# Two conditioned layers of feed-forward, retention and convolution mixing, feed-forward

A Trainium2 kernel in Tile, and a series of changes to it. Each change is traced through the code, then its result is given.

The kernel runs a two-layer trunk over 576 token columns, 512 prompt and 64 sample, in two halves of 288. Weights other than the `ada` ones arrive through `nc.sync` in three `raw` buffers; `pump` loads them in key order and splits each into `hi` tiles on ScalarE and `lo` tiles on VectorE, so that `three` can form an almost full-precision product from three TensorE matmuls. Normalised and modulated activations stand in `hh` and `hl`, written chunk by chunk by `mods` for prompt columns and several chunks at a time by `mod_sample` for sample columns. Conditioning values come from `ada_unit` and `ada_done`, and background work such as `retention` is written as generators whose pieces are placed between the main steps. Dependencies between tile accesses order the engines, and pools with fixed buffer counts per tag decide when a new tile may be written.

## The inputs

The reference program's inputs, by name, type and shape:

~~~text
x_prompt: float32 [1, 512, 1024]
x_sample: float32 [8, 8, 1024]
c_prompt: float32 [1, 1024]
c_sample: float32 [8, 1024]
state_ret: float32 [2, 8, 8, 64, 128]
state_conf: float32 [2, 8, 30, 512]
state_sconv: float32 [2, 8, 2, 512]
w_ada: float32 [2, 1024, 9216]
b_ada: float32 [2, 9216]
g_ffn1: float32 [2, 1024]
w1_a: float32 [2, 1024, 2816]
w3_a: float32 [2, 1024, 2816]
w2_a: float32 [2, 2816, 1024]
g_mix: float32 [2, 1024]
w_in: float32 [2, 1024, 8704]
b_gate: float32 [2, 3072]
ret_gn_g: float32 [2, 1024]
w_ret_out: float32 [2, 1024, 1024]
conf_conv_w: float32 [2, 31, 512]
conf_conv_b: float32 [2, 512]
conf_ln_g: float32 [2, 512]
conf_ln_b: float32 [2, 512]
w_conf_out: float32 [2, 512, 1024]
sc_conv_w: float32 [2, 3, 512]
w_sc_out: float32 [2, 512, 1024]
w_o: float32 [2, 1024, 1024]
g_ffn2: float32 [2, 1024]
w1_b: float32 [2, 1024, 2816]
w3_b: float32 [2, 1024, 2816]
w2_b: float32 [2, 2816, 1024]
g_final: float32 [1024]
~~~

## The kernel

This version passes the check below. Parts that the changes do not touch are left out, as marked.

~~~python
from collections import deque
import numpy as np
import concourse.bass as bass
import concourse.tile as tile
from concourse import mybir
F32 = mybir.dt.float32
F32R = mybir.dt.float32r
I32 = mybir.dt.int32
AF = mybir.ActivationFunctionType
ALU = mybir.AluOpType
PSUM = bass.MemoryType.PSUM
L, D, S, NB, TS = 2, 1024, 512, 8, 8
H, DK, DV = 8, 64, 128
FT = 22
GROUPS = ((0, 6), (6, 8), (14, 8))
HB = 288
NT = 576
NP1 = S - HB
KC = 31
RAW, WB, AHEAD, ADA = 3, 5, 4, 12
POOLK = ((3, 6), (1, 3, 5, 7))
AT = 2
TAPS = 3, 2, 4
SLOTS, TEMPS = 38, 12
V_ADA, V_G1, V_GM, V_G2, V_BG, V_GN, V_CW, V_CB, V_LG, V_LB, V_SW = np.cumsum(
    [0, 72, 8, 8, 8, 24, 8, 124, 4, 4, 4]).tolist()
NV = V_SW + 12
SH1, SC1, GT1, SH2, SC2, GT2, SH3, SC3, GT3 = range(9)
C_MASK, C_SMASK, C_QT, C_KD, C_KDS, C_CD, C_BM, C_BM2, C_ID = np.cumsum(
    [0, 1024, 256, 512, 8, 8, 4, 64, 8]).tolist()
NC = C_ID + 128
T_Q, T_K, T_G, T_CA, T_CB, T_SB, T_SC, T_SX, T_GL = 0, 4, 8, 16, 20, 24, 28, 32, 36
def go(g, n):
    for _ in range(n):
        next(g, None)
def whole(g):
    while True:
        try:
            next(g)
        except StopIteration as e:
            return e.value
class Trunk:
    def __init__(self, nc, tc, d, o, ctx):
        self.nc, self.tc, self.d, self.o = nc, tc, d, o
        pool = lambda name, **k: ctx.enter_context(tc.tile_pool(name=name, **k))
        self.cp = pool("const", bufs=1)
        self.wp = pool("weights", bufs=1)
        self.sp = pool("slots", bufs=SLOTS)
        self.tp = pool("temps", bufs=TEMPS)
        self.pp = pool("psum", bufs=1, space=PSUM)
        self.dp = pool("dram", bufs=1, space=bass.MemoryType.DRAM)
        self.n = 0
        self.steps = []
        self.spare = set()
        self.bg = deque()
        self.rate, self.taps = 1, 3
        self.later = []
        self.hold = True
        self.ada_sb = None
    def name(self, s):
        self.n += 1
        return f"{s}{self.n}"
    def slot(self, shape, dt=F32, what="s"):
        return self.sp.tile(shape, dt, tag="s", name=self.name(what))
    def temp(self, shape, dt=F32, what="t"):
        return self.tp.tile(shape, dt, tag="t", name=self.name(what))
    def lin(self, n=512):
        return self.pp.tile([128, n], F32, tag="lin", bufs=5, name=self.name("pl"))
    def mis(self, n=512):
        return self.pp.tile([128, n], F32, tag="mis", bufs=3, name=self.name("pm"))
    def source(self, key):
        kind, l, *r = key
        a = self.d[kind][l]
        if kind in ("w2a", "w2b"):
            m, g = r
            f, n = GROUPS[g]
            return a[m][:, f * 128:(f + n) * 128], n * 128
        for i in r:
            a = a[i]
        return a, 1024
    def start(self):
        self.keys = [k for ks, _ in self.steps for k in ks]
        self.at = {k: i for i, k in enumerate(self.keys)}
        assert len(self.at) == len(self.keys)
        self.order = np.cumsum([k[0] not in ("ada", "do") for k in self.keys]).tolist()
        self.raw, self.late, self.split = deque(), deque(), {}
        self.n_dma = self.held = self.whole = self.live = self.cur = 0
    def rest(self):
        while self.late:
            lo, t, hi = self.late.popleft()
            self.nc.vector.tensor_sub(lo, t, hi.bitcast(F32))
    def pump(self, later=False):
        nc = self.nc
        while True:
            went = False
            if self.n_dma < len(self.keys) and self.keys[self.n_dma][0] == "do":
                getattr(self, self.keys[self.n_dma][1])()
                self.n_dma += 1
                went = True
            elif self.n_dma < len(self.keys) and self.keys[self.n_dma][0] == "ada":
                if self.whole < ADA and self.n_dma <= self.cur + 2 * ADA:
                    key = self.keys[self.n_dma]
                    self.split[key] = self.slot([128, 512], what="ada")
                    nc.sync.dma_start(self.split[key], self.source(key)[0])
                    self.n_dma += 1
                    self.whole += 1
                    went = True
            elif self.n_dma < len(self.keys) and self.held < RAW:
                src, n = self.source(self.keys[self.n_dma])
                t = self.wp.tile([128, 1024], F32, tag="raw", bufs=RAW, name=self.name("raw"))
                nc.sync.dma_start(t[:, :n], src)
                self.raw.append((self.n_dma, t, n))
                self.n_dma += 1
                self.held += 1
                went = True
            if self.raw and not self.hold and self.order[self.raw[0][0]] <= self.order[self.cur] + AHEAD:
                key = self.keys[self.raw[0][0]]
                spare = key in self.spare
                if spare or self.live < WB:
                    _, t, n = self.raw.popleft()
                    if spare:
                        w = [[self.slot([128, 512], F32R, "w") for _ in range(2)] for _ in range(2)]
                    else:
                        w = [[self.wp.tile([128, 1024], F32R, tag=x, bufs=WB, name=self.name(x))] for x in ("hi", "lo")]
                        self.live += 1
                    for i, (hi, lo) in enumerate(zip(*w)):
                        c = slice(512 * i, 512 * i + (512 if spare else n))
                        m = c.stop - c.start
                        nc.scalar.copy(hi[:, :m], t[:, c])
                        self.late.append((lo[:, :m], t[:, c], hi[:, :m]))
                    if not later:
                        self.rest()
                    self.split[key] = w
                    self.held -= 1
                    went = True
            if not went:
                return
    def use(self, key, later=False):
        self.cur = max(self.cur, self.at[key])
        self.pump(later)
        return self.split[key]
    def free(self, key):
        if key[0] == "ada":
            self.whole -= 1
        elif key not in self.spare:
            self.live -= 1
        del self.split[key]
    def tick(self):
        self.pump()
        self.ada_done()
        later, self.later = self.later, []
        for fn in later:
            fn()
        for _ in range(self.rate):
            if not self.bg:
                return
            try:
# ... lines 158 to 160 left out
    def drain(self):
        while self.bg:
            try:
                next(self.bg[0])
            except StopIteration:
                self.bg.popleft()
    def three(self, ps, w, kk, x, half, first, last):
        mm = self.nc.tensor.matmul
        i, at = divmod(kk, 8 // len(w[0]))
        hi, lo = w[0][i], w[1][i]
        c = slice(at * 128, (at + 1) * 128)
        t = slice(half * HB, (half + 1) * HB)
        mm(ps[:, :HB], hi[:, c], x[0][:, t], start=first, stop=False)
        mm(ps[:, :HB], hi[:, c], x[1][:, t], start=False, stop=False)
        mm(ps[:, :HB], lo[:, c], x[0][:, t], start=False, stop=last)
    def run(self, w, xs, half, k0=0, at=None, hook=None):
        ps = self.lin(HB)
        for i, x in enumerate(xs):
            self.three(ps, w, k0 + i, x, half, i == 0, i == len(xs) - 1)
            if i == at:
                hook()
        return ps
    def split_act(self, hi, lo, src, bias=None):
        nc = self.nc
        nc.scalar.copy(hi, src)
        nc.vector.tensor_sub(lo, src, hi.bitcast(F32))
    def setup(self):
        nc, cp, d = self.nc, self.cp, self.d
        self.cc = cp.tile([128, C_ID], F32, name="cc")
        self.vec = cp.tile([128, L * NV + 8], F32, name="vec")
        self.ones = cp.tile([128, 128], F32, name="ones")
        self.one512 = cp.tile([128, 128], F32, name="one512")
        self.cs = cp.tile([128, 8, 32], F32, name="cs")
        self.hh = cp.tile([128, 8, NT], F32R, name="hh")
        self.hl = cp.tile([128, 8, NT], F32R, name="hl")
        self.ada = [cp.tile([128, 72, 9], F32, name=f"ada{l}") for l in range(L)]
        self.h = [(self.hh[:, k], self.hl[:, k]) for k in range(8)]
        c = self.temp([128, 72])
        nc.sync.dma_start(c, d["c"])
        nc.gpsimd.memset(self.cs, 0.0)
        nc.gpsimd.memset(self.ones, 1.0)
        nc.gpsimd.memset(self.one512, 1.0 / 512)
# ... lines 203 to 208 left out
        self.ident = cp.tile([128, 128], F32, name="ident")
        nc.gpsimd.dma_start(self.vec, d["vec"])
        nc.gpsimd.dma_start(self.ident, d["const"][:, C_ID:C_ID + 128])
        nc.scalar.activation(self.cs[:, :, 0:9], c[:].rearrange("p (k n) -> p k n", n=9), AF.Silu)
    def more_x(self):
        self.nc.sync.dma_start(self.xs, self.d["xs"])
        for k in range(8):
            self.nc.sync.dma_start(self.x[k][:, HB:], self.d["x"][k][:, HB:])
    def v(self, l, at, n):
        return self.vec[:, l * NV + at:l * NV + at + n]
    def ada_unit(self, l, b, k):
        nc = self.nc
        if k == 0:
            self.ada_done()
            self.ps_ada = self.mis(256)
        for i in range(2):
            key = ("ada", l, b, k, i)
            w = self.use(key)
            c, r = k // 4, 2 * (k % 4) + i
            for j in range(4):
                nc.tensor.matmul(self.ps_ada[32 * j:32 * j + 32, 128 * c:128 * c + 128], self.cs[:, r],
                                 w[:, 128 * j:128 * j + 128], start=(r == 0), stop=(r == 7))
            self.free(key)
        if k == 7:
            self.ada_sb = l, b, self.temp([128, 256])
            nc.vector.tensor_copy(self.ada_sb[2], self.ps_ada)
    def ada_done(self):
        if not self.ada_sb:
            return
        nc = self.nc
        l, b, sb = self.ada_sb
        self.ada_sb = None
        pt = self.mis(256)
        for j in range(2):
            nc.tensor.transpose(pt[:, j * 128:(j + 1) * 128], sb[:, j * 128:(j + 1) * 128], self.ident)
        pv = pt[:].rearrange("p (h j r) -> p j h r", h=2, j=4)
        for s, k, i, n in (((SH1, 4 * b, 0, 4), (SC1, 4 * b, 4, 4)) if b < 2 else ((b, 0, 0, 8),)):
            at = 8 * s + k
            out = self.ada[l][:, at:at + n, :]
            bias = self.v(l, V_ADA + at, n)
            nc.vector.tensor_add(out.rearrange("p (j h) c -> p j h c", h=2), pv[:, i // 2:(i + n) // 2, :, 0:9],
                                 bias.rearrange("p (j h) -> p j h", h=2)[:, :, :, None]
                                 .broadcast_to([128, n // 2, 2, 9]))
            if s in (SC1, SC2, SC3):
                g = self.v(l, {SC1: V_G1, SC2: V_GM, SC3: V_G2}[s] + k, n)
                nc.vector.scalar_tensor_tensor(out, out, 1.0, g[:, :, None].broadcast_to([128, n, 9]),
                                               ALU.add, ALU.mult)
            elif s in (GT1, GT3):
                nc.vector.tensor_scalar_mul(out, out, 0.5)
    def rsqrt(self, v, n):
# ... lines 259 to 263 left out
        nc.vector.tensor_scalar(y.bitcast(I32), v.bitcast(I32), 1, None, ALU.logical_shift_right)
        yield
        nc.vector.tensor_scalar(y.bitcast(I32), y.bitcast(I32), -1, 0x5F3759DF, ALU.mult, ALU.add)
        yield
        for _ in range(3):
# ... lines 269 to 274 left out
        return y
    def stats(self, ssq, half, n, eps):
        nc = self.nc
        ps = self.mis(8)
        for j in range(3):
            a = half * HB + 96 * j
            nc.tensor.matmul(ps[:96, j:j + 1], ssq[:, a:a + 96], self.ones[:, 0:1], start=True, stop=True)
        yield
        v = self.temp([128, 3])
        nc.vector.tensor_scalar(v[:96], ps[:96, 0:3], 1.0 / n, eps, ALU.mult, ALU.add)
        yield
        y = yield from self.rsqrt(v[:96], 3)
        dg = self.temp([128, 3, 96])
        nc.vector.tensor_mul(dg[:96], self.ident[:96, None, 0:96].broadcast_to([96, 3, 96]),
                             y[:, :, None].broadcast_to([96, 3, 96]))
        return dg
    def spread(self, dg):
        ps = self.mis(HB)
        for j in range(3):
            self.nc.tensor.matmul(ps[:, 96 * j:96 * j + 96], self.ones[:96, :], dg[:96, j],
                                  start=True, stop=True)
        return ps
    def new_norm(self):
        self.ssq = self.slot([128, NT], what="ssq")
    def square(self, m, half, pool=False):
        nc = self.nc
        out = self.ssq[:, half * HB:(half + 1) * HB]
        to = out if m == 0 else self.temp([128, HB])[:]
        for a, b, x in ((0, HB, self.x[m][:, :HB]),) if half == 0 else (
                (0, NP1, self.x[m][:, HB:]), (NP1, HB, self.xs[:, m])):
            if pool:
                nc.gpsimd.tensor_mul(to[:, a:b], x, x)
            else:
                nc.scalar.activation(to[:, a:b], x, AF.Square)
        add = (nc.gpsimd if pool else nc.vector).tensor_add
        return (lambda: add(out, out, to)) if m else (lambda: None)
    def mods(self, l, sh, ps, half, early=False):
        nc = self.nc
        a = self.ada[l]
        n = HB if half == 0 else NP1
        c = slice(half * HB, half * HB + n)
        def halves(k, t):
            s = a[:, 8 * sh + k, 0:1]
            hi = self.hh[:, k, c]
            nc.scalar.activation(hi, t, AF.Identity, bias=s)
            if k not in POOLK[half]:
                nc.vector.scalar_tensor_tensor(self.hl[:, k, c], t, s, hi.bitcast(F32), ALU.add, ALU.subtract)
            else:
                z = self.temp([128, HB])[:, :n]
                nc.scalar.activation(z, t, AF.Identity, bias=s)
                nc.gpsimd.tensor_sub(self.hl[:, k, c], z, hi.bitcast(F32))
        before = None
        for k in range(8):
            t = self.temp([128, HB])[:, :n]
            g = a[:, 8 * (sh + 1) + k, 0:1]
            nc.vector.scalar_tensor_tensor(t, self.x[k][:, c], g, ps[:, :n], ALU.mult, ALU.mult)
            if before:
                halves(*before)
            before = k, t
            if k == 3 and early:
                halves(*before)
                before = None
            if k < 7:
                yield
        halves(*before)
        yield
    def mod_sample(self, l, sh, ps, k0=0, n=8):
        nc = self.nc
        a = self.ada[l]
        r = self.temp([128, 64])
        nc.scalar.copy(r, ps[:, NP1:HB])
        t = self.slot([128, n, 64])
        nc.gpsimd.tensor_mul(t, self.xs[:, k0:k0 + n], r[:, None, :].broadcast_to([128, n, 64]))
        tv = t[:].rearrange("p k (b t) -> p k b t", b=8)
        bc = lambda s: a[:, 8 * s + k0:8 * s + k0 + n, 1:9][:, :, :, None].broadcast_to([128, n, 8, 8])
        nc.gpsimd.tensor_mul(tv, tv, bc(sh + 1))
        nc.gpsimd.tensor_add(tv, tv, bc(sh))
        def finish():
            hi = self.hh[:, k0:k0 + n, S:]
            nc.scalar.copy(hi, t)
            nc.gpsimd.tensor_sub(self.hl[:, k0:k0 + n, S:], t, hi.bitcast(F32))
        return finish
    def end(self, keys, xs, post, last):
        ws = [self.use(k) for k in keys]
        for k, w in zip(keys, ws):
            post(k, 0, self.run(w, xs, 0))
        st = {}
        def stats():
            st["d"] = whole(self.stats(self.ssq, 0, D, 1e-6))
        def spread():
            st["g"] = last(self.spread(st["d"]))
            go(st["g"], 2)
        for i, (k, w) in enumerate(zip(keys, ws)):
            ps = self.run(w, xs, 1, 0, {0: 4, 1: 6}.get(i), {0: stats, 1: spread}.get(i))
            self.free(k)
            if i == 2:
                go(st["g"], 2)
            elif i == 3:
                go(st["g"], 1)
            add = post(k, 1, ps, False)
            if i == 0:
                self.pump(True)
            elif i < 3:
                go(st["g"], 1)
            add()
            if i == 3:
                go(st["g"], 1)
            self.rest()
    def outer(self, ws, half, hooks={}):
        ps = [self.lin(HB) for _ in ws]
        for k in range(8):
            for w, p in zip(ws, ps):
                self.three(p, w, k, self.h[k], half, k == 0, k == 7)
            if k in hooks:
                hooks[k]()
        return ps
    def begin(self, l, sh, pairs, post):
        st = {}
        def stats():
            st["d"] = whole(self.stats(self.ssq, 1, D, 1e-6))
        def spread():
            pr = self.spread(st["d"])
            st["s"] = self.mod_sample(l, sh, pr)
            st["g"] = self.mods(l, sh, pr, 1)
            go(st["g"], 2)
        more = lambda: go(st["g"], 2)
        ws = [self.use(k, True) for k in pairs[0]]
        ps = self.outer(ws, 0, {3: stats, 4: self.rest, 7: spread})
        more()
        post(pairs[0], 0, ps)
        st["s"]()
        ws = [self.use(k) for k in pairs[1]]
        ps = self.outer(ws, 0, {1: more, 3: more})
        post(pairs[1], 0, ps)
        for pair in pairs:
            ps = self.outer([self.use(k) for k in pair], 1)
            for k in pair:
                self.free(k)
            self.pump()
            post(pair, 1, ps)
    def row(self, dg):
        r = self.temp([128, HB])
        self.nc.scalar.copy(r, self.spread(dg))
        return r
    def first_unit(self, u):
        if u[2] == 0:
            self.new_norm()
            for k in range(8):
                self.square(k, 0)()
        elif u[2] == 7:
            self.adds = [self.square(k, 1) for k in range(8)]
        self.ada_unit(*u)
        if u[2] == 3:
            self.dg = whole(self.stats(self.ssq, 0, D, 1e-6))
        elif u[2] == 5:
            self.r0 = self.row(self.dg)
        elif u[2] == 7:
            for add in self.adds[:4]:
                add()
    def begin_first(self, l, sh, pair, post):
        st = {}
        def stats():
            st["d"] = yield from self.stats(self.ssq, 1, D, 1e-6)
        for add in self.adds[4:]:
            add()
        g0, s1 = self.mods(l, sh, self.r0, 0, True), stats()
        self.hold = False
        ws = [self.use(k, True) for k in pair]
        self.hold = True
        for _ in range(4):
            go(s1, 4)
            go(g0, 1)
        self.rest()
        ps = [[self.lin(HB) for _ in ws] for _ in range(2)]
        def products(half, k0):
            for k in range(k0, k0 + 4):
                for w, p in zip(ws, ps[half]):
                    self.three(p, w, k, self.h[k], half, k == 0, k == 7)
        for k in range(2):
            self.ada_unit(0, 1, k)
        r1 = self.row(st["d"])
        finish = self.mod_sample(l, sh, r1, 0, 4)
        g1 = self.mods(l, sh, r1, 1, True)
        go(g1, 4)
        finish()
        products(0, 0)
        for k in range(2, 6):
            self.ada_unit(0, 1, k)
        products(1, 0)
        for k in range(6, 8):
            self.ada_unit(0, 1, k)
        self.ada_done()
        self.hold = False
        finish = self.mod_sample(l, sh, r1, 4, 4)
        go(g0, 4)
        go(g1, 4)
        finish()
        for half in range(2):
            products(half, 4)
        for half in range(2):
            post(pair, half, ps[half])
        for k in pair:
            self.free(k)
    def residual(self, l, gate, final):
        def post(key, half, ps, now=True):
            nc = self.nc
            m = key[2]
            a = self.ada[l]
            g = a[:, 8 * gate + m, 0:1]
            if half == 0:
                x = self.x[m][:, :HB]
                nc.vector.scalar_tensor_tensor(x, ps[:, :HB], g, x, ALU.mult, ALU.add)
            else:
                x = self.x[m][:, HB:]
                nc.vector.scalar_tensor_tensor(x, ps[:, :NP1], g, x, ALU.mult, ALU.add)
                t = self.temp([128, 8, 8])
                gs = a[:, 8 * gate + m, 1:9]
                nc.vector.tensor_mul(t, ps[:, NP1:HB].rearrange("p (b t) -> p b t", b=8),
                                     gs[:, :, None].broadcast_to([128, 8, 8]))
                xs = self.xs[:, m]
                nc.gpsimd.tensor_add(xs, xs, t[:].rearrange("p b t -> p (b t)"))
            add = self.square(m, half, not now and m < 7) if final else lambda: None
            if now:
                add()
            return add
        return post
    def ffn(self, l, ab, sh, fill, first, last):
        w1, w3, w2 = "w1" + ab, "w3" + ab, "w2" + ab
        fill = deque(fill)
        g = {}
        def post(pair, half, ps):
            nc = self.nc
            f = pair[0][2]
            if half == 0:
                g[f] = (self.slot([128, NT], F32R, "ghi"), self.slot([128, NT], F32R, "glo"))
            c = slice(half * HB, (half + 1) * HB)
            s = self.temp([128, HB])
            nc.scalar.activation(s, ps[0][:, :HB], AF.Silu)
            nc.vector.tensor_mul(s, s, ps[1][:, :HB])
            self.split_act(g[f][0][:, c], g[f][1][:, c], s[:])
        def add_fill(n):
            for _ in range(min(n, len(fill))):
                u = fill.popleft()
                self.steps.append(([("ada", *u, i) for i in range(2)], lambda u=u: self.ada_unit(*u)))
# ... lines 519 to 521 left out
        def opening():
            if first:
                self.begin_first(l, sh, pairs[0], post)
            else:
                self.begin(l, sh, pairs[:2], post)
        def pair_step(pair):
            ws = [self.use(k) for k in pair]
            for half in range(2):
                ps = []
                for w, k in zip(ws, pair):
                    ps.append(self.run(w, self.h, half))
                    if half == 1:
                        self.free(k)
                    self.tick()
                post(pair, half, ps)
# ... lines 537 to 571 left out
    def mixer(self, l, last):
# ... lines 573 to 605 left out
        def qk_post(pair, half, ps):
            t = pair[0][2]
            rot((t % 4) // 2, "q" if t < 4 else "k", half, ps)
        def qk_keys(g):
            return [[win(T_Q + 2 * g), win(T_Q + 2 * g + 1)], [win(T_K + 2 * g), win(T_K + 2 * g + 1)]]
        def qk0():
            self.taps = TAPS[0]
            self.cos, self.sin = self.slot([128, NT]), self.slot([128, NT])
            nc.sync.dma_start(self.cos, d["cos"])
            nc.sync.dma_start(self.sin, d["sin"])
            self.begin(l, SH2, qk_keys(0), qk_post)
            self.xd = self.dp.tile([8, 128, S], F32, tag="xd", bufs=2, name=self.name("xd"))
            for k in range(8):
                nc.gpsimd.dma_start(self.xd[k], self.x[k])
            self.x = None
        def pair_step(pair, post):
            ws = [self.use(k) for k in pair]
            for half in range(2):
                ps = []
                for w, k in zip(ws, pair):
                    ps.append(self.run(w, self.h, half))
                    if half == 1:
                        self.free(k)
                    self.tick()
                post(pair, half, ps)
# ... lines 631 to 749 left out
        def branch_steps(which, n, ms=range(8)):
            for m in ms:
                if which == "r":
                    keys = [("wro", l, m), win(T_GL + 8 * n + m)]
                else:
                    b = {"s": "wso", "c": "wco"}[which]
                    keys = ([(b, l, m // 2)] if m % 2 == 0 else []) + [win(T_GL + 8 * n + m)]
                st.append((keys, lambda m=m: branch(which, n, m)))
            if 7 in ms:
                st.append(([], lambda: pr.pop(which)))
# ... lines 760 to 903 left out
        def reload():
            self.x = []
            for k in range(8):
                t = self.slot([128, S], what="x")
                nc.gpsimd.dma_start(t, self.xd[k])
                self.x.append(t)
            self.new_norm()
# ... lines 911 to 928 left out
    def finish_retention(self):
        while 0 not in self.on or 1 not in self.on:
            try:
                next(self.bg[0])
            except StopIteration:
                self.bg.popleft()
    def retention(self, l, g, q, k, v):
# ... lines 936 to 939 left out
        s0, s0t = {}, {}
        def load(j):
            s0[j], s0t[j] = self.slot([128, 512], what="s0"), self.slot([128, 512], what="s0t")
            nc.sync.dma_start(s0[j], d["s0"][l, 4 * g + j])
            nc.sync.dma_start(s0t[j], d["s0t"][l, 4 * g + j])
# ... lines 945 to 957 left out
        mv = self.cp.tile([128, 18, 2], F32, tag="mv", bufs=2, name=self.name("mv"))
        def head_stats(on, n, at):
            for i in range(n):
                b = self.temp([128, 6])
                nc.vector.bn_stats(b, on[:, 128 * i:128 * i + 128])
                nc.vector.bn_aggr(mv[:, at + i], b)
        on = []
        state = None
        for c in range(4):
# ... lines 967 to 980 left out
            kd = self.temp([128, 4, 64])
            nc.vector.tensor_mul(kd, pk[:].rearrange("p (h d) -> p h d", h=4),
                                 cc[:, C_KD + 4 * g:C_KD + 4 * g + 4][:, :, None].broadcast_to([128, 4, 64]))
            yield
            po = []
            for par in range(2):
                pm = self.mis(256)
                for p in range(2):
                    e = slice(128 * p, 128 * p + 128)
                    j = 2 * p + par
                    mm(pm[:, e], sc[:, par, e], v[c][:, 128 * j:128 * j + 128], start=True, stop=(c == 0))
                    if c:
                        mm(pm[:, e], qd[p][rows(par), t], state[rows(par), e], start=False, stop=True)
                po.append(pm)
            pu = self.mis(256)
            for p in range(2):
                for par in range(2):
                    j = 2 * p + par
                    mm(pu[rows(par), 128 * p:128 * p + 128], kd[:, j], v[c][:, 128 * j:128 * j + 128],
                       start=True, stop=True)
            ot = self.slot([128, 512], what="on")
            for par in range(2):
                nc.scalar.copy(ot[:, 256 * par:256 * par + 256], po[par])
            new = self.temp([128, 256])
            if c == 0:
                nc.scalar.copy(new, pu)
            else:
                for p in range(2):
                    e = slice(128 * p, 128 * p + 128)
                    nc.vector.scalar_tensor_tensor(new[:, e], state[:, e],
                                                   cc[:, C_CD + 2 * g + p:C_CD + 2 * g + p + 1],
                                                   pu[:, e], ALU.mult, ALU.add)
            state = new
            head_stats(ot, 4, 4 * c)
            on.append(ot)
            if c == 3:
                load(0)
            yield
        for p in range(2):
            nc.gpsimd.dma_start(o["retp"][l, 4 * g + 2 * p:4 * g + 2 * p + 2].rearrange("h d e -> (h d) e"),
                                state[:, 128 * p:128 * p + 128])
        pk = self.mis(256)
        for p in range(2):
            nc.tensor.transpose(pk[:64, 128 * p:128 * p + 128], k[p][:, S:], self.ident)
        ps = self.mis(128)
        for p in range(2):
            for par in range(2):
                mm(ps[rows(par), 64 * p:64 * p + 64], k[p][rows(par), S:], q[p][rows(par), S:], start=True, stop=True)
        kd = self.temp([128, 4, 64])
        nc.vector.tensor_mul(kd[:64], pk[:64].rearrange("p (h d) -> p h d", h=4),
                             cc[:64, C_KDS + 4 * g:C_KDS + 4 * g + 4][:, :, None].broadcast_to([64, 4, 64]))
        sc = self.temp([128, 128])
        nc.vector.tensor_mul(sc, ps, cc[:, C_SMASK + 128 * g:C_SMASK + 128 * g + 128])
        yield
        po = self.mis(256)
        gam = lambda j: float((1.0 - 2.0 ** (-5.0 - (4 * g + j))) ** TS)
        for j in range(4):
            p, par = divmod(j, 2)
            if j < 3:
                load(j + 1)
            qe = self.temp([128, 4, 64])
            for b2 in range(2):
                bm = cc[rows(par), C_BM + 32 * b2:C_BM + 32 * b2 + 32].rearrange("p (k b) -> p k b", k=4)
                nc.gpsimd.tensor_mul(qe[rows(b2)].rearrange("p k (b t) -> p k b t", b=8),
                                     qd[p][rows(par), S:].rearrange("p (b t) -> p b t", b=8)[:, None]
                                     .broadcast_to([64, 4, 8, 8]),
                                     bm[:, :, :, None].broadcast_to([64, 4, 8, 8]))
            ke = self.slot([128, 8, 64], what="ke")
            nc.gpsimd.tensor_mul(ke[:64], kd[:64, j][:, None].broadcast_to([64, 8, 64]),
                                 cc[:64, C_BM2:C_BM2 + 8][:, :, None].broadcast_to([64, 8, 64]))
            yield
            e = slice(128 * p, 128 * p + 128)
            mm(po[rows(par), e], sc[rows(par), 64 * p:64 * p + 64], v[4][rows(par), 128 * j:128 * j + 128],
               start=True, stop=False)
            for kt in range(4):
                mm(po[rows(par), e], qe[:, kt], s0[j][:, 128 * kt:128 * kt + 128], start=False, stop=(kt == 3))
            pn = self.mis()
            mm(pn, v[4][:64, 128 * j:128 * j + 128], ke[:64].rearrange("p b d -> p (b d)"), start=True, stop=True)
            nc.vector.scalar_tensor_tensor(s0t[j], s0t[j], gam(j), pn, ALU.mult, ALU.add)
            nc.gpsimd.dma_start(o["rets"][l, 4 * g + j], s0t[j])
            del s0[j], s0t[j]
            yield
        ons = self.temp([128, 256])
        nc.scalar.copy(ons, po)
        head_stats(ons, 2, 16)
        vv = self.temp([128, 18])
        nc.vector.tensor_scalar_add(vv, mv[:, :, 1], 1e-5)
        r = whole(self.rsqrt(vv[:], 18))
        yield
        for c in range(5):
            t = on[c] if c < 4 else ons
            for i in range(4 if c < 4 else 2):
                a = t[:, 128 * i:128 * i + 128]
                n = 4 * c + i
                nc.vector.tensor_scalar(a, a, mv[:, n, 0:1], r[:, n:n + 1], ALU.subtract, ALU.mult)
            yield
        self.on[g] = (on, ons)
    def build(self):
        nc = self.nc
        def last(l, sh):
            return lambda pr: self.mods(l, sh, pr, 0)
        def consts():
            self.nc.gpsimd.dma_start(self.cc, self.d["const"][:, :C_ID])
        units = lambda l, b0: [(l, b, k) for b in range(b0, 9) for k in range(8)]
        for u in units(0, 0)[:8]:
            self.steps.append(([("ada", *u, i) for i in range(2)], lambda u=u: self.first_unit(u)))
        self.steps.append(([], self.ada_done))
        def final(pr, half=0):
            nc = self.nc
            n = HB if half == 0 else NP1
            c = slice(half * HB, half * HB + n)
            for k in range(8):
                g = self.vec[:, L * NV + k:L * NV + k + 1]
                t = self.slot([128, HB], what="y")
                nc.vector.scalar_tensor_tensor(t[:, :n], self.x[k][:, c], g, pr[:, :n], ALU.mult, ALU.mult)
                if half:
                    nc.vector.scalar_tensor_tensor(t[:, NP1:], self.xs[:, k], g, pr[:, NP1:], ALU.mult, ALU.mult)
                nc.sync.dma_start(self.o["y"][k][:, half * HB:(half + 1) * HB], t)
                yield
# ... lines 1100 to 1106 left out
        def closing():
            go(final(self.spread(whole(self.stats(self.ssq, 1, D, 1e-6))), 1), 8)
# ... lines 1109 to 1114 left out
def constants():
    c = np.zeros((128, NC), np.float32)
    lg = np.log(1.0 - 2.0 ** (-5.0 - np.arange(H)))
    i = np.arange(128)
    c[:, C_ID:C_ID + 128] = np.eye(128)
    dif = i[None, :] - i[:, None]
    dec = np.where(dif[None] >= 0, np.exp(np.maximum(dif, 0)[None] * lg[:, None, None]), 0.0)
    m = dec.reshape(2, 2, 2, 128, 128).transpose(3, 0, 2, 1, 4)
    c[:, C_MASK:C_MASK + 1024] = m.reshape(128, 1024)
    tok = np.arange(64)
    same = tok[:, None] // 8 == tok[None, :] // 8
    ds = tok[None, :] - tok[:, None]
    sm = np.where((ds >= 0)[None] & same[None], np.exp(np.maximum(ds, 0)[None] * lg[:, None, None]), 0.0)
    sm = sm.reshape(4, 2, 64, 64).transpose(1, 2, 0, 3)
    c[:, C_SMASK:C_SMASK + 256] = sm.reshape(128, 256)
    qt = np.exp((i + 1.0)[None, :] * lg[:, None])
    c[:, C_QT:C_QT + 512] = np.repeat(qt.reshape(4, 2, 1, 128).transpose(1, 2, 0, 3), 64, 1).reshape(128, 512)
    c[:, C_KD:C_KD + 8] = np.exp((127.0 - i)[:, None] * lg[None])
    c[:64, C_KDS:C_KDS + 8] = np.exp((7.0 - tok % 8)[:, None] * lg[None])
    c[:, C_CD:C_CD + 4] = np.repeat(np.exp(128 * lg).reshape(4, 2).T[:, None], 64, 1).reshape(128, 4)
    bm = np.zeros((2, 4, 8))
    for b in range(8):
        bm[b % 2, b // 2, b] = 1
    c[:, C_BM:C_BM + 64] = bm.reshape(1, 64)
    c[:64, C_BM2:C_BM2 + 8] = tok[:, None] // 8 == np.arange(8)[None]
    pos = np.concatenate([np.arange(S), np.tile(4096 + np.arange(TS), NB)]).astype(np.float32)
    fr = (10000.0 ** (-np.arange(32) / 32)).astype(np.float32)
    ang = (pos[None, :] * fr[:, None]).astype(np.float64)
    cos = np.tile(np.cos(ang), (4, 1)).astype(np.float32)
    sin = np.tile(np.sin(ang), (4, 1)).astype(np.float32)
    return c, cos, sin
def layouts(a):
    C = np.ascontiguousarray
# ... lines 1148 to 1150 left out
    wide = lambda w: C(w.reshape(L, 4, 2, 128, w.shape[2] // 512, 512).transpose(0, 4, 1, 3, 2, 5)
                       .reshape(L, w.shape[2] // 512, 4, 128, 1024))
    pairs = lambda w: C(w.reshape(L, 4, 128, 4, 2, 128).transpose(0, 3, 2, 4, 1, 5).reshape(L, 4, 128, 1024))
    halves = lambda w: w.reshape(L, D, 2, 4, 2, 32).transpose(0, 1, 2, 4, 3, 5).reshape(L, D, 512)
    win = a["w_in"]
# ... lines 1156 to 1158 left out
    cT = np.concatenate([a["c_prompt"], a["c_sample"]], 0).T
    d["c"] = C(cT.reshape(8, 128, 9).transpose(1, 0, 2).reshape(128, 72))
    vec = np.concatenate([
        vt(a["b_ada"], 72), vt(a["g_ffn1"], 8), vt(a["g_mix"], 8), vt(a["g_ffn2"], 8), vt(a["b_gate"], 24),
        vt(a["ret_gn_g"], 8),
        a["conf_conv_w"].reshape(L, KC, 4, 128).transpose(0, 3, 2, 1).reshape(L, 128, 124),
        vt(a["conf_conv_b"], 4), vt(a["conf_ln_g"], 4), vt(a["conf_ln_b"], 4),
        a["sc_conv_w"].reshape(L, 3, 4, 128).transpose(0, 3, 2, 1).reshape(L, 128, 12)], 2)
    d["vec"] = C(np.concatenate([vec[0], vec[1], a["g_final"].reshape(8, 128).T], 1))
    d["const"], d["cos"], d["sin"] = constants()
    wa = a["w_ada"].reshape(L, D, 18, 512)
    wa = np.concatenate([wa[:, :, [0, 2, 1, 3]], wa[:, :, 4:]], 2)
    d["ada"] = C(wa.reshape(L, 8, 128, 9, 4, 2, 128).transpose(0, 3, 5, 1, 2, 4, 6).reshape(L, 9, 8, 2, 128, 512))
    d["w1a"], d["w3a"], d["w2a"] = blocks(a["w1_a"]), blocks(a["w3_a"]), blocks(a["w2_a"])
    d["w1b"], d["w3b"], d["w2b"] = blocks(a["w1_b"]), blocks(a["w3_b"]), blocks(a["w2_b"])
    d["win"] = blocks(np.concatenate([halves(win[..., 0:512]), halves(win[..., 512:1024]), win[..., 2048:]], 2))
    d["v"] = wide(win[..., 1024:2048])
    d["wro"], d["wo"] = blocks(a["w_ret_out"]), blocks(a["w_o"])
    d["wco"], d["wso"] = pairs(a["w_conf_out"]), pairs(a["w_sc_out"])
    sr = a["state_ret"]
    d["s0"] = C(sr.reshape(L, 4, 2, H, DK, DV).transpose(0, 3, 2, 4, 1, 5).reshape(L, H, 128, 512))
    d["s0t"] = C(sr.transpose(0, 2, 4, 1, 3).reshape(L, H, DV, NB * DK))
    d["conf"] = C(a["state_conf"].reshape(L, NB, KC - 1, 4, 128).transpose(0, 3, 4, 1, 2))
    d["sconv"] = C(a["state_sconv"].reshape(L, NB, 2, 4, 128).transpose(0, 3, 4, 1, 2))
    return d
OUTS = {
    "y": (8, 128, NT), "retp": (L, H, DK, DV), "rets": (L, H, DV, NB * DK), "cfp": (L, 4, 128, KC - 1),
    "cfs": (L, 4, 128, NB, KC - 1), "scp": (L, 4, 128, 2), "scs": (L, 4, 128, NB, 2),
}
def program(shapes):
    from contextlib import ExitStack
    import concourse.bacc as bacc
    nc = bacc.Bacc("TRN2", target_bir_lowering=False, num_devices=1)
    d = {n: nc.dram_tensor(f"in_{n}", list(s), F32, kind="ExternalInput").ap() for n, s in shapes.items()}
    o = {n: nc.dram_tensor(f"out_{n}", list(s), F32, kind="ExternalOutput").ap() for n, s in OUTS.items()}
    with tile.TileContext(nc) as tc, ExitStack() as ctx:
        Trunk(nc, tc, d, o, ctx).build()
    return nc
def kernel(**inputs):
# ... lines 1198 to 1202 left out
    C = np.ascontiguousarray
# ... lines 1204 to 1214 left out
~~~

## The check

Each version is built for the chip and then run in the instruction-level simulator with its race detector on. The run must end, and the outputs must be finite and agree with the reference within bounds. A version can fail by a data race (a PSUM bank conflict among them), a semaphore race, a deadlock, NaN or inf, wrong values, a read of memory that it has not written, or a refusal by the build. The simulator fills memory that was never written with NaN and refuses most reads of bytes that still belong to an earlier tile. Tile gives a tile its slot at its first write; tiles of one tag take their slots in the order in which the code first writes them, while other ready work may be reordered; a deadlock over slots is found when the kernel is built.

## Change 1, to the kernel above

~~~diff
--- before.py
+++ after.py
@@ -343,7 +343,7 @@
         a = self.ada[l]
         r = self.temp([128, 64])
         nc.scalar.copy(r, ps[:, NP1:HB])
-        t = self.slot([128, n, 64])
+        t = (self.slot if n > 4 else self.temp)([128, n, 64])
         nc.gpsimd.tensor_mul(t, self.xs[:, k0:k0 + n], r[:, None, :].broadcast_to([128, n, 64]))
         tv = t[:].rearrange("p k (b t) -> p k b t", b=8)
         bc = lambda s: a[:, 8 * s + k0:8 * s + k0 + n, 1:9][:, :, :, None].broadcast_to([128, n, 8, 8])
@@ -393,9 +393,9 @@
         def stats():
             st["d"] = whole(self.stats(self.ssq, 1, D, 1e-6))
         def spread():
-            pr = self.spread(st["d"])
-            st["s"] = self.mod_sample(l, sh, pr)
-            st["g"] = self.mods(l, sh, pr, 1)
+            r = self.spread(st["d"])
+            st["s"] = self.mod_sample(l, sh, r)
+            st["g"] = self.mods(l, sh, r, 1)
             go(st["g"], 2)
         more = lambda: go(st["g"], 2)
         ws = [self.use(k, True) for k in pairs[0]]
@@ -450,23 +450,21 @@
             for k in range(k0, k0 + 4):
                 for w, p in zip(ws, ps[half]):
                     self.three(p, w, k, self.h[k], half, k == 0, k == 7)
-        for k in range(2):
+        for k in range(4):
             self.ada_unit(0, 1, k)
         r1 = self.row(st["d"])
+        for k in range(4, 8):
+            self.ada_unit(0, 1, k)
         finish = self.mod_sample(l, sh, r1, 0, 4)
         g1 = self.mods(l, sh, r1, 1, True)
         go(g1, 4)
         finish()
         products(0, 0)
-        for k in range(2, 6):
-            self.ada_unit(0, 1, k)
-        products(1, 0)
-        for k in range(6, 8):
-            self.ada_unit(0, 1, k)
         self.ada_done()
         self.hold = False
         finish = self.mod_sample(l, sh, r1, 4, 4)
         go(g0, 4)
+        products(1, 0)
         go(g1, 4)
         finish()
         for half in range(2):
~~~

The change gives `mod_sample` a `temp` tile for four chunks or fewer, runs all eight second-block `ada_unit` calls before the sample modulation, and moves `products(1, 0)` after `go(g0, 4)`. Two things are to be checked: whether the twelve `temps` buffers cover `t` until `finish` beside `self.r0`, `r1` and `ada_sb`, and whether `products(1, 0)` reads only chunks of `hh` and `hl` already written.

`t` for four chunks is [128, 4, 64], and its last readers are the two instructions in `finish`. While the first `go(g1, 4)` stands in between, four `temps` tiles still have readers to come: `self.r0` for `go(g0, 4)`, `r1`, `ada_sb` for the transposes in `ada_done`, and `t`. `mods` adds at most three at once: the chunk's own tile, the one in `before`, and `z` for a chunk in `POOLK`. That is seven of twelve. By the second `mod_sample`, `ada_sb` has been read, so the peak there is six. `begin` asks for eight chunks and stays in `slots`.

`products(1, 0)` reads chunks 0 to 3 at columns 288 to 575. The first `go(g1, 4)` writes columns 288 to 511, since `early` completes chunk 3 in the fourth step, and the first `finish` writes 512 to 575; both precede it. Chunks 4 to 7 use the block-1 values, which `ada_done` writes after all eight units. `go(g0, 4)`, `go(g1, 4)` and the second `finish` come after that and before `products(half, 4)`, so every chunk is written before it is read.

Verdict: it passes the check.

Result: the version passed the check.

## Change 2, to the kernel above

This one passes the check and is taken as given; a later change starts from it.

~~~diff
--- before.py
+++ after.py
@@ -450,25 +450,24 @@
             for k in range(k0, k0 + 4):
                 for w, p in zip(ws, ps[half]):
                     self.three(p, w, k, self.h[k], half, k == 0, k == 7)
-        for k in range(2):
+        for k in range(4):
             self.ada_unit(0, 1, k)
         r1 = self.row(st["d"])
+        for k in range(4, 8):
+            self.ada_unit(0, 1, k)
         finish = self.mod_sample(l, sh, r1, 0, 4)
         g1 = self.mods(l, sh, r1, 1, True)
         go(g1, 4)
         finish()
         products(0, 0)
-        for k in range(2, 6):
-            self.ada_unit(0, 1, k)
-        products(1, 0)
-        for k in range(6, 8):
-            self.ada_unit(0, 1, k)
         self.ada_done()
         self.hold = False
         finish = self.mod_sample(l, sh, r1, 4, 4)
         go(g0, 4)
+        products(1, 0)
+        finish()
         go(g1, 4)
-        finish()
+        self.quota = len(self.keys)
         for half in range(2):
             products(half, 4)
         for half in range(2):
@@ -1015,6 +1014,7 @@
             on.append(ot)
             if c == 3:
                 load(0)
+                load(1)
             yield
         for p in range(2):
             nc.gpsimd.dma_start(o["retp"][l, 4 * g + 2 * p:4 * g + 2 * p + 2].rearrange("h d e -> (h d) e"),
~~~

## Change 3, on top of change 2

~~~diff
--- before.py
+++ after.py
@@ -399,13 +399,14 @@
             go(st["g"], 2)
         more = lambda: go(st["g"], 2)
         ws = [self.use(k, True) for k in pairs[0]]
-        ps = self.outer(ws, 0, {3: stats, 4: self.rest, 7: spread})
-        more()
-        post(pairs[0], 0, ps)
-        st["s"]()
-        ws = [self.use(k) for k in pairs[1]]
-        ps = self.outer(ws, 0, {1: more, 3: more})
-        post(pairs[1], 0, ps)
+        ps = self.outer(ws, 0, {3: stats, 4: self.rest})
+        ws = [self.use(k, True) for k in pairs[1]]
+        def first():
+            more()
+            st["s"]()
+            self.rest()
+            post(pairs[0], 0, ps)
+        post(pairs[1], 0, self.outer(ws, 0, {0: spread, 1: first, 3: more, 5: more}))
         for pair in pairs:
             ps = self.outer([self.use(k) for k in pair], 1)
             for k in pair:
@@ -465,9 +466,8 @@
         finish = self.mod_sample(l, sh, r1, 4, 4)
         go(g0, 4)
         products(1, 0)
+        go(g1, 4)
         finish()
-        go(g1, 4)
-        self.quota = len(self.keys)
         for half in range(2):
             products(half, 4)
         for half in range(2):
@@ -1014,7 +1014,6 @@
             on.append(ot)
             if c == 3:
                 load(0)
-                load(1)
             yield
         for p in range(2):
             nc.gpsimd.dma_start(o["retp"][l, 4 * g + 2 * p:4 * g + 2 * p + 2].rearrange("h d e -> (h d) e"),
~~~

The change starts the second pair's products in `begin` before the first pair's `post`, moves `spread` into them, and takes out the extra `load(1)` and the `self.quota` line. Two things are to be checked: whether every `lo` tile of `pairs[1]` is written by `rest` before `three` reads it, and whether `lin` and `mis` have buffers for both pairs' sums and `pr` until their last reads.

`pump` splits weights in key order while `order` is within `AHEAD`, 4, of the current key and either the key is in `self.spare` or `live` is below `WB`, 5. The two pairs are four weights, so the `use(k, True)` calls on `pairs[0]` already reach the last key of `pairs[1]`. Any subtractions of theirs still left in `late` are issued by the hook `4: self.rest` inside the first `outer`, which ends before any `three` of `pairs[1]` is issued. A split made by the second `use(k, True)` belongs to a key after both pairs, and `first` calls `self.rest()` for it.

`lin` has five buffers. The first `outer` takes two and the second two more, so four are live when `first` posts `pairs[0]`; the name `ps` still holds that pair. In `mis`, the tile of `stats` is read before `spread` writes `pr`. `mods` has eight steps on `pr`: two in `spread` and two each in `first`, hook 3 and hook 5. Its last read is therefore issued within this `outer`, before the half-1 products. One `mis` buffer for `pr` and one for a `ps_ada` fit in three.

Verdict: it passes the check.

Result: the version passed the check.

## Change 4, on top of change 1

~~~diff
--- before.py
+++ after.py
@@ -55,7 +55,7 @@
         self.bg = deque()
         self.rate, self.taps = 1, 3
         self.later = []
-        self.hold = True
+        self.quota = 0
         self.ada_sb = None
     def name(self, s):
         self.n += 1
@@ -113,11 +113,12 @@
                 self.n_dma += 1
                 self.held += 1
                 went = True
-            if self.raw and not self.hold and self.order[self.raw[0][0]] <= self.order[self.cur] + AHEAD:
+            if self.raw and self.quota and self.order[self.raw[0][0]] <= self.order[self.cur] + AHEAD:
                 key = self.keys[self.raw[0][0]]
                 spare = key in self.spare
                 if spare or self.live < WB:
                     _, t, n = self.raw.popleft()
+                    self.quota -= 1
                     if spare:
                         w = [[self.slot([128, 512], F32R, "w") for _ in range(2)] for _ in range(2)]
                     else:
@@ -343,7 +344,7 @@
         a = self.ada[l]
         r = self.temp([128, 64])
         nc.scalar.copy(r, ps[:, NP1:HB])
-        t = (self.slot if n > 4 else self.temp)([128, n, 64])
+        t = self.slot([128, n, 64])
         nc.gpsimd.tensor_mul(t, self.xs[:, k0:k0 + n], r[:, None, :].broadcast_to([128, n, 64]))
         tv = t[:].rearrange("p k (b t) -> p k b t", b=8)
         bc = lambda s: a[:, 8 * s + k0:8 * s + k0 + n, 1:9][:, :, :, None].broadcast_to([128, n, 8, 8])
@@ -413,7 +414,7 @@
             self.pump()
             post(pair, 1, ps)
     def row(self, dg):
-        r = self.temp([128, HB])
+        r = self.slot([128, HB])
         self.nc.scalar.copy(r, self.spread(dg))
         return r
     def first_unit(self, u):
@@ -438,9 +439,9 @@
         for add in self.adds[4:]:
             add()
         g0, s1 = self.mods(l, sh, self.r0, 0, True), stats()
-        self.hold = False
+        self.quota = 2
         ws = [self.use(k, True) for k in pair]
-        self.hold = True
+        self.ada_unit(0, 1, 0)
         for _ in range(4):
             go(s1, 4)
             go(g0, 1)
@@ -450,23 +451,26 @@
             for k in range(k0, k0 + 4):
                 for w, p in zip(ws, ps[half]):
                     self.three(p, w, k, self.h[k], half, k == 0, k == 7)
-        for k in range(4):
+        for k in range(1, 5):
             self.ada_unit(0, 1, k)
         r1 = self.row(st["d"])
-        for k in range(4, 8):
+        for k in range(5, 8):
             self.ada_unit(0, 1, k)
         finish = self.mod_sample(l, sh, r1, 0, 4)
+        self.quota = 2
+        self.pump(True)
+        finish()
         g1 = self.mods(l, sh, r1, 1, True)
         go(g1, 4)
-        finish()
+        self.rest()
         products(0, 0)
         self.ada_done()
-        self.hold = False
         finish = self.mod_sample(l, sh, r1, 4, 4)
         go(g0, 4)
         products(1, 0)
+        finish()
         go(g1, 4)
-        finish()
+        self.quota = len(self.keys)
         for half in range(2):
             products(half, 4)
         for half in range(2):
~~~

The change replaces `hold` with a counted `quota`, moves `row` and `mod_sample` tiles to `slots`, and issues two `ada_unit` calls, two weight splits and both `finish` calls earlier. Two things are to be checked: whether the `quota` of two goes to exactly the keys in `pair` before `use` returns them, and whether `slots` holds `self.r0`, `r1` and `t` beside the tiles already live there.

`quota` is 0 until `begin_first`, so no weight is split earlier, and `raw` is a first-in deque whose first entries are the keys of `pair`. `live` is 0, and both keys lie within `AHEAD`. Each split does `popleft` and takes one from `quota`, so the two units go to these two keys before the second `use` returns, and the pumps inside `ada_unit` then only load.

`ADA` limits the `ada` tiles in `slots` to 12. Counting eight chunks of `self.x`, `self.xs` and `ssq` there as well gives 22; `self.r0`, `r1` and one `t` make 25 of 38. Only one `t` is live, because the first `finish()` is its last reader and stands before the second `mod_sample`. The `ghi` and `glo` tiles are taken by `post`, after the products.

`pump(True)` leaves two subtractions in `late`. The `self.rest()` before `products(0, 0)` issues them, ahead of the second `mod_sample`, so they and the `raw` buffers they free do not wait for its `t`.

Verdict: it passes the check.

Result: the version passed the check.
